# A change to a kernel

A Trainium2 kernel in raw Bass. Each change is traced through the code before it is run; then its result is given, and at the end why.

## The inputs

From the reference program:

~~~python
D_MODEL = 2048
BATCH = 1
SEQ = 256
DEPTH = 2
N_DIFF_HEADS = 4
DIFF_HEAD_DIM = 128
DIFF_V_DIM = 2 * DIFF_HEAD_DIM
N_DIFF_MAPS = 2 * N_DIFF_HEADS
Q_BLOCK = 128
N_RET_HEADS = 4
RET_KEY_DIM = 256
RET_V_DIM = 256
RET_CHUNK = 128
ROPE_BASE = 10000.0
NUM_BUCKETS = 32
MAX_DISTANCE = 128
POOL_WINDOWS = (2, 4, 8, 16)
N_POOL_GROUPS = 4
POOL_GROUP_DIM = D_MODEL // N_POOL_GROUPS
D_FF = 5632
CONV_WIDTH = 3
EPS = 1e-6
NEG_INF = -1e30
DIFF_QK_WIDTH = N_DIFF_HEADS * 2 * DIFF_HEAD_DIM
DIFF_V_WIDTH = N_DIFF_HEADS * DIFF_V_DIM
RET_QK_WIDTH = N_RET_HEADS * RET_KEY_DIM
RET_V_WIDTH = N_RET_HEADS * RET_V_DIM
IN_SPLITS = (DIFF_QK_WIDTH, DIFF_QK_WIDTH, DIFF_V_WIDTH,
             RET_QK_WIDTH, RET_QK_WIDTH, RET_V_WIDTH, RET_V_WIDTH)
IN_WIDTH = sum(IN_SPLITS)
MIX_WIDTH = DIFF_V_WIDTH + RET_V_WIDTH
N_PAR_LAYERS = (DEPTH + 1) // 2
N_POOL_LAYERS = DEPTH // 2
kernel_name = "hybrid_diffattn_retention_pool_convffn"
_drawn_inputs = setup_inputs
def setup_inputs(seed: int = 0) -> dict:
    key = jax.random.key(seed)
    ks = jax.random.split(key, 20)
    f32 = jnp.float32
    nrm = lambda k, shape, s: jax.random.normal(k, shape, f32) * s
    return {
        "x": nrm(ks[0], (BATCH, SEQ, D_MODEL), 1.0),
        "rel_bias": nrm(ks[1], (NUM_BUCKETS, N_DIFF_MAPS), 0.5),
        "mix_norm": 1.0 + nrm(ks[2], (DEPTH, D_MODEL), 0.02),
        "ffn_norm": 1.0 + nrm(ks[3], (DEPTH, D_MODEL), 0.02),
        "final_norm": 1.0 + nrm(ks[4], (D_MODEL,), 0.02),
        "w_in": nrm(ks[5], (N_PAR_LAYERS, D_MODEL, IN_WIDTH), D_MODEL ** -0.5),
        "w_out": nrm(ks[6], (N_PAR_LAYERS, MIX_WIDTH, D_MODEL), MIX_WIDTH ** -0.5),
        "lam_q1": nrm(ks[7], (N_PAR_LAYERS, DIFF_HEAD_DIM), 0.1),
        "lam_k1": nrm(ks[8], (N_PAR_LAYERS, DIFF_HEAD_DIM), 0.1),
        "lam_q2": nrm(ks[9], (N_PAR_LAYERS, DIFF_HEAD_DIM), 0.1),
        "lam_k2": nrm(ks[10], (N_PAR_LAYERS, DIFF_HEAD_DIM), 0.1),
        "diff_subln": 1.0 + nrm(ks[11], (N_PAR_LAYERS, DIFF_V_DIM), 0.02),
        "pool_w": nrm(ks[12], (N_POOL_LAYERS, N_POOL_GROUPS, POOL_GROUP_DIM, POOL_GROUP_DIM), POOL_GROUP_DIM ** -0.5),
        "pool_scale": 1.0 + nrm(ks[13], (N_POOL_LAYERS, D_MODEL), 0.02),
        "w_up": nrm(ks[14], (DEPTH, D_MODEL, 2 * D_FF), D_MODEL ** -0.5),
        "conv_w": nrm(ks[15], (DEPTH, CONV_WIDTH, 2 * D_FF), CONV_WIDTH ** -0.5),
        "conv_b": nrm(ks[16], (DEPTH, 2 * D_FF), 0.01),
        "w_down": nrm(ks[17], (DEPTH, D_FF, D_MODEL), D_FF ** -0.5),
    }
def setup_inputs(seed=0):
    import zlib
    import numpy as np
    out = dict(_drawn_inputs(seed))
    spreads = {}
    factors = {'ffn_norm': 3.319,
     'final_norm': 2.865,
     'lam_k1': 3.146,
     'lam_q2': 3.07,
     'diff_subln': 5.341,
     'pool_scale': 4.934,
     'conv_b': 6.905}
    for name, (base, spread) in spreads.items():
        noise = np.random.default_rng([zlib.crc32(name.encode()), seed]).standard_normal(out[name].shape)
        drawn = base * np.exp(spread * noise) if base else spread * noise
        out[name] = __import__('jax').numpy.asarray(drawn.astype(out[name].dtype))
    for name, factor in factors.items():
        out[name] = (out[name] * factor).astype(out[name].dtype)
    return out
~~~

## The kernel

This version passes the check below. Parts that the changes do not touch are left out, as marked.

~~~python
import math
from contextlib import ExitStack
import concourse.bass as bass
from concourse import mybir
ALU = mybir.AluOpType
ACT = mybir.ActivationFunctionType
AX = mybir.AxisListType
F32 = mybir.dt.float32
F32R = mybir.dt.float32r
P = 128
EPS = 1e-6
LAM_INIT = 0.8 - 0.6 * math.exp(-0.3 * 0)
# ... lines 13 to 16 left out
def trunk_kernel(nc, xT, rel_bias, norm_g, w_in, w_out, lam, subln, pool_w, pool_scale,
                 w_up, conv, w_down, bucket_onehot, rot_cos, rot_sin, decay, pool_matrix, ident_in, flip_in, outT):
    D, S = xT.shape
# ... lines 20 to 28 left out
    BD = rel_bias.shape[1]
    NB = rel_bias.shape[0]
    SPAN = bucket_onehot.shape[1]
    QK_SCALE = float(P) ** -0.5
    HEAD_V = 256
    GROUPS = [(0, "s"), (1024, "q"), (2048, "t"), (512, "q"), (1536, "q"), (2560, "t"),
              (3072, "q"), (4096, "q"), (5120, "t"), (3584, "q"), (4608, "q"), (5632, "t"),
              (6144, "q"), (6656, "f")]
    NG_IN = len(GROUPS)
    HALF = COLS // 2
    ACCS = [(G, 2 * half, 4 * G + 2 * half, 2) for G, (_, kind) in enumerate(GROUPS) if kind == "f" for half in range(2)]
    ACCS += [(G, 0, 4 * G, 4) for G, (_, kind) in enumerate(GROUPS) if kind != "f"]
    ACCS.sort()
    ACC_AT = {a[2]: i for i, a in enumerate(ACCS)}
    ACC_END = {a[2] + a[3] - 1: i for i, a in enumerate(ACCS)}
    ACC_OUT = [sum(2 if GROUPS[a[0]][1] in "sq" else 1 for a in ACCS[:i + 1]) for i in range(len(ACCS))]
    QUAD_GROUPS = [G for G, (_, kind) in enumerate(GROUPS) if kind == "q"]
    U_IN = 0
    U_OUT = U_IN + NG_IN * 4
    U_UP = [U_OUT + 16, 0]
    U_DN = [U_UP[0] + 8 * PAIRS, 0]
    U_POOL = U_DN[0] + DN_UNITS * DN_GROUPS
    U_UP[1] = U_POOL + 4
    U_DN[1] = U_UP[1] + 8 * PAIRS
    G_OUT = ACC_OUT[-1]
    G_UP = [G_OUT + 4, 0]
    G_DN = [G_UP[0] + 2 * PAIRS, 0]
    G_POOL = G_DN[0] + DN_GROUPS
    G_UP[1] = G_POOL + 4
    G_DN[1] = G_UP[1] + 2 * PAIRS
    DN_USES = [(DN_UNITS - s + RAW_SLOTS - 1) // RAW_SLOTS for s in range(RAW_SLOTS)]
    R_IN = [0] * 4
    R_OUT = [NG_IN] * 4
    R_UP = [[n + 4 for n in R_OUT], None]
    R_DN = [[n + 2 * PAIRS for n in R_UP[0]], None]
    R_POOL = [n + DN_GROUPS * m for n, m in zip(R_DN[0], DN_USES)]
    R_UP[1] = [n + 1 for n in R_POOL]
    R_DN[1] = [n + 2 * PAIRS for n in R_UP[1]]
    H_BASE = [0, DT, 2 * DT, 3 * DT]
    NORM_COLS = [slice(0, S + 2), slice(0, S), slice(S, S + 2), slice(0, S), slice(0, S)]
    SQ_GROUPS = [4, 4, 3, 4, 3]
    SQ_ADDS = [5, 5, 7, 5, 4]
    SQ_BASE = [sum(SQ_ADDS[:n]) for n in range(6)]
    POOL_BANKS = [4, 6, 0, 2]
    ATTN_START = (12, 16, 24, 27)
    RET_START = (39, 42, 47, 49)
    SQUARES_AT = tuple(at + 6 for at in ATTN_START) + tuple(at + 3 for at in RET_START)
    HEAD_INVERT = ((136, 137), (139, 141), (152, 153), (156, 157), (198, 199), (201, 202), (216, 217))
    HEAD_MIX = ((138, 139, 140), (143, 144, 145), (154, 155, 156), (158, 159, 160))
    RET_NORM = (200, 203, 218)
# ... lines 79 to 84 stand in the diff
    TAIL = 3
    NORM_AT = (1, 0)
    NEAR = [P + w for w in POOL_WINDOWS]
    ctx = ExitStack()
    with ctx:
        mixer = ExitStack()
        def sb(name, shape, dt=F32, stack=ctx):
            return stack.enter_context(nc.sbuf_tensor(name, shape, dt))
        x = sb("x", [P, DT, S])
        h = sb("h", [P, DT, 2 * S], F32R)
        raw = sb("raw", [P, RAW_SLOTS, KT, COLS])
        hi = sb("hi", [P, KT, COLS], F32R)
        lo = sb("lo", [P, KT, COLS], F32R)
        sqacc = sb("sqacc", [P, 4, S])
        sqt = sb("sqt", [P, 4, S])
        rstd = sb("rstd", [P, S + 2])
        rms = sb("rms", [P, S + 2])
        gains = sb("gains", [P, 5, DT])
        cw = sb("cw", [P, DEPTH, 2 * FT, 4])
        pscale = sb("pscale", [P, DT])
        pool_m = sb("pool_m", [P, 4, S + P])
        ones = sb("ones", [P, P])
        eps = sb("eps", [P, 1])
        spare = sb("spare", [P, 1])
        ident = sb("ident", [P, P])
        with mixer:
            qb = [sb(f"q{i}", [P, 4, S], stack=mixer) for i in range(2)]
            kb = [sb(f"k{i}", [P, 4, S], stack=mixer) for i in range(2)]
            vb = [sb(f"v{i}", [P, 2, COLS], stack=mixer) for i in range(2)]
            bias = sb("bias", [P, BD, S], stack=mixer)
            heads = sb("heads", [P, 8, S], stack=mixer)
            mixed = sb("mixed", [P, DT, 2 * S], F32R, stack=mixer)
            ssq = sb("ssq", [P, 4, S], stack=mixer)
            cos = sb("cos", [P, S], stack=mixer)
            sin = sb("sin", [P, S], stack=mixer)
            dec = sb("dec", [P, 4, S], stack=mixer)
            sc = sb("sc", [P, 2, 384], stack=mixer)
            am = sb("am", [P, 384], stack=mixer)
            amT = sb("amT", [P, 384], stack=mixer)
            sqo = sb("sqo", [P, 2, S], stack=mixer)
            sq_hi = sb("sq_hi", [P, S], F32R, stack=mixer)
            sq_lo = sb("sq_lo", [P, S], F32R, stack=mixer)
            ones_r = sb("ones_r", [P, P], F32R, stack=mixer)
            rot = sb("rot", [P, 3, 2, S], stack=mixer)
            mt = sb("mt", [P, 2, S], stack=mixer)
            onehot = sb("onehot", [NB + 1, SPAN], stack=mixer)
            relb = sb("relb", [NB + 1, BD], stack=mixer)
            strip = sc[0:BD, 0, :]
            lamv = sb("lamv", [P, 4], stack=mixer)
            lamp = sb("lamp", [P, 4], stack=mixer)
# ... lines 135 to 152 left out
        ps = ctx.enter_context(nc.psum_tensor("ps", [P, 8, 512], F32))
        def sem(name):
            return ctx.enter_context(nc.semaphore(name))
# ... lines 156 to 169 left out
        sq_added = sem("sq_added")
        norm_sum = sem("norm_sum")
        rms_done = sem("rms_done")
        rstd_ready = sem("rstd_ready")
        setup = sem("setup")
        strip_mm = sem("strip_mm")
        strip_sb = sem("strip_sb")
        strip_out = sem("strip_out")
        bias_in = sem("bias_in")
        sqo_folded = sem("sqo_folded")
        lam_prod = sem("lam_prod")
        lam_sum = sem("lam_sum")
        lam_exp = sem("lam_exp")
        lam_done = sem("lam_done")
        score_mm = sem("score_mm")
        biased = sem("biased")
        rowmax = sem("rowmax")
        negmaxed = sem("negmaxed")
        exped = sem("exped")
        inverted = sem("inverted")
        map1 = sem("map1")
        map2 = sem("map2")
        am_turned = sem("am_turned")
        maps_sent = sem("maps_sent")
        am_there = [sem(f"am_there{i}") for i in range(4)]
        rotA = sem("rotA")
        rotated = sem("rotated")
        rscore_mm = sem("rscore_mm")
        decayed = sem("decayed")
        head_mm = sem("head_mm")
        head_kept = sem("head_kept")
        squares_hi = sem("squares_hi")
        squares_lo = sem("squares_lo")
        ones_rounded = sem("ones_rounded")
        ssq_mm = sem("ssq_mm")
        ssq_kept = sem("ssq_kept")
        head_rms = sem("head_rms")
        head_rstd = sem("head_rstd")
        gated_r = sem("gated_r")
        ret_normed = sem("ret_normed")
        mix_f32 = sem("mix_f32")
        mix_hi = sem("mix_hi")
        mix_lo = sem("mix_lo")
        x_half = sem("x_half")
        m_turned = sem("m_turned")
        m_first = sem("m_first")
        m_in = [sem(f"m_in{i}") for i in range(4)]
        x_turned = sem("x_turned")
        half_in = sem("half_in")
        rows_turned = sem("rows_turned")
# ... lines 220 to 225 stand in the diff
        rows_out = sem("rows_out")
        quad_in = [sem(f"quad_in{i}") for i in range(4)]
        y0 = sem("y0")
        y1 = sem("y1")
        y2 = sem("y2")
        silu_done = sem("silu_done")
        gated = sem("gated")
        act_hi = sem("act_hi")
        act_lo = sem("act_lo")
        z_ready = sem("z_ready")
        pooled_mm = sem("pooled_mm")
        weighted = sem("weighted")
        x_rows = sem("x_rows")
        x_there = [sem(f"x_there{i}") for i in range(4)]
        tail_mm = sem("tail_mm")
        base_mm = sem("base_mm")
        base_ready = sem("base_ready")
        rows_added = sem("rows_added")
        rows_squared = sem("rows_squared")
        token_rms = sem("token_rms")
        token_rstd = sem("token_rstd")
        rstd_mm = sem("rstd_mm")
        rstd_copied = sem("rstd_copied")
        scaler = sem("scaler")
        columns_mm = sem("columns_mm")
        columns_out = sem("columns_out")
        out_ready = sem("out_ready")
        out_pool = sem("out_pool")
        out_done = sem("out_done")
        turned_u = sqt[:, :, :].rearrange("p q e -> p (q e)")
        quads_u = sqacc[:, :, :].rearrange("p q e -> p (q e)")
        turned_f = heads[:, 0:4, :].rearrange("p q e -> p (q e)")
        quads_f = heads[:, 4:8, :].rearrange("p q e -> p (q e)")
        turned_v = yv[:, :, :].rearrange("p q e -> p (q e)")
        quads_v = yg[:, :, :].rearrange("p q e -> p (q e)")
        turned_m = qb[0][:, :, :].rearrange("p q e -> p (q e)")
        quads_m = qb[1][:, :, :].rearrange("p q e -> p (q e)")
        x_turned_rows = yv[:, :, :].rearrange("p q e -> p (q e)")
        x_tok = x[:, 12:16, :].rearrange("p q e -> p (q e)")
        y_tok = u[:, :, :].rearrange("p (t k) s -> p t (k s)", t=2)
        LAST_BANK = 4 - 4 * ((G_DN[1] + 3) % 2)
        token = [slice(t * P, (t + 1) * P) for t in range(2)]
        RSTD_BANKS = ((5 - LAST_BANK, 3 + LAST_BANK),
                      (2 + LAST_BANK, 4 - LAST_BANK))
        def tail_weights(i):
            if i == TAIL - 1:
                return hi, lo
            return h[:, 8 * i:8 * i + KT, :], h[:, 8 * i + KT:8 * i + 2 * KT, :]
        rstd_b = rstd[:, 0:S]
        rstd_2 = rstd_b.unsqueeze(1).to_broadcast([P, 2, S])
        rstd_4 = rstd_b.unsqueeze(1).to_broadcast([P, 4, S])
        def acc_banks(i):
            return ps[:, 2 * (i % 2):2 * (i % 2) + 2, :]
        def by_block(view):
            return view.rearrange("p t (b s) -> p t b s", b=2)
        def mirrored(view):
            return by_block(view)[:, :, :, ::-1]
        def acc_out(i):
            G, t, _, _ = ACCS[i]
            return gate[:, 4 * (G - 12) + t:4 * (G - 12) + t + 2, :]
        def wide_bank(G):
            return 4 - 4 * (G % 2)
        def x_piece(n, kt):
            return x_in[n] if kt == KT - 1 else x_tile[3 * n + kt]
        def w_piece(n, kt):
            return raw_full[n] if kt == KT - 1 else w_tile[3 * n + kt]
        block = ctx.enter_context(nc.Block())
        @block.sync
        def _(sp):
            def unit(view, k0, cols, u, slot, first):
                if first is not None:
                    sp.wait_ge(lo_done, first)
                sp.dma_start(raw[:, slot], view[:, k0:k0 + KT, cols]).then_inc(raw_full[slot], 16)
            def tiles(w):
# ... lines 300 to 313 stand in the diff
                        sp.wait_ge(am_turned, a + 1)
                        for q in range(4):
                            if a:
                                sp.wait_ge(am_there[q], 16 * a)
                        sp.dma_start(maps, am_blocks[:, :]).then_inc(maps_sent, 16)
                    if n == at + 8:
                        sp.wait_ge(maps_sent, 16 * (a + 1))
                        if a:
                            sp.wait_ge(head_mm, a)
                        for q in range(4):
                            there = amT[q * TURN:(q + 1) * TURN, :].rearrange("f (b x) -> f b x", b=4)
                            here = maps.rearrange("(b f) (q x) -> q f b x", b=4, q=4)[q]
                            sp.dma_start(there, here).then_inc(am_there[q], 16)
            win = tiles(w_in[0])
            for n in range(U_OUT):
                c, kind = GROUPS[n // 4]
                move_maps(n)
                move_quads(n)
                if kind == "f":
                    c += HALF * (n % 4 // 2)
                    sp.wait_ge(lo_done, KT * (n - 3))
                    sp.dma_start(raw[:, n % 4].rearrange("p k (a c) -> p (k a) c", a=2),
                                 win[:, 8 * (n % 2):8 * (n % 2) + 8, c:c + HALF]).then_inc(raw_full[n % 4], 16)
# ... lines 337 to 346 stand in the diff
                if n < 2:
                    for kt in range(KT):
                        t = 4 * n + kt
                        if t > 1:
                            sp.dma_start(x[:, t], tiles(xT)[:, t]).then_inc(x_piece(n, kt), 16)
                        sp.dma_start(raw[:, n, kt], win[:, t, c:c + COLS]).then_inc(w_piece(n, kt), 16)
                        if not t:
                            sp.dma_start(x[:, t], tiles(xT)[:, t]).then_inc(x_piece(n, kt), 16)
                    continue
                if n < 4:
                    sp.dma_start(x[:, 4 * n:4 * n + 4], tiles(xT)[:, 4 * n:4 * n + 4]).then_inc(x_in[n], 16)
                    for kt in range(KT):
                        sp.dma_start(raw[:, n, kt], win[:, 4 * n + kt, c:c + COLS]).then_inc(w_piece(n, kt), 16)
                    continue
                unit(win, 4 * (n % 4), slice(c, c + COLS), n, n % 4, KT * (n - 3) if n >= 4 else None)
                if n == 4:
                    for dst, src in CONSTS:
                        sp.dma_start(dst, src).then_inc(c_in, 16)
            wout = tiles(w_out[0])
            for n in range(16):
# ... lines 367 to 376 stand in the diff
                if l == 1:
                    for g in range(4):
                        unit(tiles(pool_w[0, g]), 0, slice(0, COLS), U_POOL + g, g, free_at(U_POOL, g))
                wup, wdn = tiles(w_up[l]), tiles(w_down[l])
                def up_units(i):
                    for gt in range(2):
                        for j in range(UP_UNITS):
                            n = U_UP[l] + 4 * gt + j
                            unit(wup, KT * j, bass.ds(i * COLS + gt * FF, COLS), n, j, i * (8 * KT) + KT * (n - 3))
                up_units(0)
                sp.wait_ge(evacuated, G_UP[l] + 1)
                for b in range(4):
                    for q in range(4):
                        sp.dma_start(quads_v[q * TURN:(q + 1) * TURN, b * S:(b + 1) * S],
                                     turned_v[b * TURN:(b + 1) * TURN, q * S:(q + 1) * S]).then_inc(v_there[b], 16)
                with sp.Fori(1, PAIRS) as i:
                    up_units(i)
                def down_unit(g, j):
                    unit(wdn, KT * j, bass.ds(g * COLS, COLS), U_DN[l], j % 4,
                         g * (DN_UNITS * KT) + free_at(U_DN[l], j))
                if l == 1:
                    for g in range(2):
                        for j in range(DN_UNITS):
                            down_unit(g, j)
                            if g == 1 and j == 4:
                                sp.wait_ge(x_rows, 1)
                                for b in range(4):
                                    for q in range(4):
                                        sp.dma_start(x_tok[b * TURN:(b + 1) * TURN, q * S:(q + 1) * S],
                                                     x_turned_rows[q * TURN:(q + 1) * TURN, b * S:(b + 1) * S]
                                                     ).then_inc(x_there[b], 16)
                with sp.Fori(2 * l, DN_GROUPS) as g:
                    for j in range(DN_UNITS):
                        down_unit(g, j)
            out_k = outT.rearrange("(k p) s -> p k s", p=P)
            def rows_out_of(t, g):
                src = yg[:, :, token[t]] if g == 3 else x[:, 4 * g:4 * g + 4, token[t]]
                sp.dma_start(out_k[:, 4 * g:4 * g + 4, token[t]], src).then_inc(out_done, 16)
            for t in range(2):
                sp.wait_ge(out_ready, 2 * t + 1)
                rows_out_of(t, 0)
                sp.wait_ge(out_ready, 2 * t + 2)
                rows_out_of(t, 1)
                sp.wait_ge(out_pool, t + 1)
                rows_out_of(t, 2)
                if not t:
                    sp.wait_ge(columns_out, 4)
                    rows_out_of(0, 3)
            sp.wait_ge(out_done, 16 * 8)
        @block.tensor
        def _(pe):
# ... lines 428 to 560 left out
            def attend(a):
# ... lines 562 to 567 left out
                rows = amT[:, :].rearrange("p (b c s) -> p c b s", b=4, c=3)[:, :, ::-1, ::-1]
                for t in range(2):
                    c = slice((a % 2) * HEAD_V + t * P, (a % 2) * HEAD_V + (t + 1) * P)
                    o = ps[:, 7, t * S:(t + 1) * S]
                    pe.matmul(o[:, 0:P], v[:, 0, c], rows[:, 2], start=t == 0, stop=True,
                              skip_group_check=True)
                    pe.matmul(o[:, P:2 * P], v[:, 0, c], rows[:, 0], start=False, stop=False, skip_group_check=True)
                    mm = pe.matmul(o[:, P:2 * P], v[:, 1, c], rows[:, 1], start=False, stop=True,
# ... lines 576 to 621 left out
            for n in range(U_OUT):
                G, j = divmod(n, 4)
                if n in ACC_AT:
                    i = ACC_AT[n]
                    if i >= 2 and ACCS[i - 2][0] in QUAD_GROUPS:
                        pe.wait_ge(rows_turned, QUAD_GROUPS.index(ACCS[i - 2][0]) + 1)
# ... lines 628 to 635 left out
                if GROUPS[G][1] in "tq":
                    token_unit(n, acc_banks(i), j == 0, j == 3, j, beside)
                elif GROUPS[G][1] == "f":
# ... lines 639 to 654 left out
            for g in range(4):
                G = G_OUT + g
                pe.wait_ge(evacuated, G - 1)
# ... lines 658 to 660 left out
                for j in range(4):
                    def mixed_tile(kt, j=j):
                        pe.wait_ge(mix_lo, (KT * j + kt) // 2 + 1)
                    if g < 2:
                        token_unit(U_OUT + 4 * g + j, ps[:, wide_bank(G):wide_bank(G) + 2, :], j == 0, j == 3, j,
                                   mixed_tile if g == 0 else None, mixed)
                    else:
                        wide_unit(U_OUT + 4 * g + j, 0, wide_bank(G), j == 0, j == 3, lambda kt: mixed[:, KT * j + kt, :],
                                  None, opening(j))
            for l in range(DEPTH):
# ... lines 671 to 699 left out
                def up(i, first):
                    for gt in range(2):
                        G = G_UP[l] + gt
                        pe.wait_ge(evacuated, i * 2 + G - (2 if first and gt == 0 and l == 1 else 1))
                        for j in range(UP_UNITS):
                            def split(kt):
                                pe.wait_ge(h_lo, H_BASE[2 * l + 1] + KT * j + kt + 1)
                            token_unit(U_UP[l] + 4 * gt + j, ps[:, wide_bank(G):wide_bank(G) + 2, :], j == 0,
# ... lines 708 to 716 left out
                for g in range(DN_GROUPS):
                    G = G_DN[l] + g
                    pe.wait_ge(evacuated, G - 1)
                    for j in range(DN_UNITS):
                        n, whole = U_DN[l] + DN_UNITS * g + j, j == DN_UNITS - 1
                        pe.wait_ge(act_lo, l * PAIRS + j + 1)
                        if l == 1 and g == DN_GROUPS - 1 and j == DN_UNITS - TAIL:
                            pe.wait_ge(act_lo, (l + 1) * PAIRS)
                            tail_units(n, ps[:, wide_bank(G):wide_bank(G) + 2, :], wide_bank(G + 1))
                            break
                        if l == 1 or g < DN_GROUPS - 1:
                            token_unit(n, ps[:, wide_bank(G):wide_bank(G) + 2, :], j == 0, whole, j, None, act)
                        else:
                            wide_unit(n, 0, wide_bank(G), j == 0, whole, lambda kt: act[:, KT * j + kt, :], None, opening(j))
        @block.scalar
        def _(sc_e):
# ... lines 733 to 916 left out
            def rows_away(Gv):
                sc_e.wait_ge(evacuated, Gv + 1)
                sc_e.dma_start(bounce, turned_u).then_inc(rows_out, 16)
            def quads_back(past, kt):
                if kt == 1:
                    sc_e.wait_ge(rows_out, past)
                for q in ((), (0, 1), (2,), (3,))[kt]:
                    there = quads_u[q * TURN:(q + 1) * TURN, :].rearrange("f (b e) -> f b e", b=4)
                    here = bounce.rearrange("(b f) (q e) -> q f b e", b=4, q=4)[q]
                    sc_e.dma_start(there, here).then_inc(quad_in[q], 16)
# ... lines 927 to 933 left out
            for l in range(DEPTH):
# ... lines 935 to 965 left out
                def up_windows(i, kind, peel):
                    for j in range(UP_UNITS):
                        n = U_UP[l] + 4 * kind + j
                        spread = None
                        if l == 0 and kind == 0 and j == 1 and peel:
                            spread = h_spread(3, 1, G_UP[0])
                        if j == 0 and not peel:
                            spread = lambda kt: conv0(i * 2 + (l * 2 * PAIRS - 2 + kind), i - 1, l, kind, [kt])
                        if j == 2 and not peel:
                            spread = lambda kt: quads_back(i * 32 + 16 * (l * (2 * PAIRS - 1) + kind - 1), kt)
                        if l == 1 and kind == 0 and j == 0 and peel:
                            spread = first_h
                        if l == 1 and kind == 0 and j in (1, 2) and peel:
                            spread = h_spread(j + 1, 3, G_POOL + j + 2)
                        w_hi(n, i * (8 * KT), j, (i * 2 + (R_UP[l][j] + kind + 1)) * 16, spread)
# ... lines 981 to 1085 left out
        def _(ve):
# ... lines 1087 to 1106 left out
                    ve.tensor_tensor(sqt[:, 0:2, :], sqt[:, 0:2, :], sqt[:, 2:4, :], ALU.add).then_inc(sq_added, 1)
                if step == 1:
                    ve.wait_ge(sq_added, SQ_BASE[3] - 2)
                    ve.tensor_tensor(sqt[:, 0, :], sqt[:, 0, :], sqt[:, 1, :], ALU.add).then_inc(sq_added, 1)
                if step == 2:
                    ve.wait_ge(sq_added, SQ_BASE[3] - 1)
                    ve.tensor_tensor(sqacc[:, 0, :], sqacc[:, 0, :], sqt[:, 0, :], ALU.add).then_inc(sq_added, 1)
            def h_lo_group(n, g, gain, ms=range(4)):
                for m in ms:
                    t = 4 * g + m
                    ve.wait_ge(h_hi, H_BASE[n] + t + 1)
                    ve.scalar_tensor_tensor(h[:, t, S:2 * S], x[:, t, :], gains[:, gain, t:t + 1],
                                            h[:, t, 0:S].bitcast(F32), ALU.mult, ALU.subtract).then_inc(h_lo, 1)
            def invert(n, kt=None):
                w = NORM_COLS[n]
                if kt is None:
                    ve.wait_ge(rms_done, n + 1)
                else:
                    if kt == 0:
                        ve.wait_ge(rms_done, n + 1)
                    w = slice(kt * (S // 4), (kt + 1) * (S // 4) + (w.stop - S if kt == 3 else 0))
                ins = ve.reciprocal(rstd[:, w], rms[:, w])
                if kt is None or kt == 3:
                    ins.then_inc(rstd_ready, 1)
            def take_out(i):
                G, t, n, units = ACCS[i]
                acc = acc_banks(i)
                kind = GROUPS[G][1]
                if kind == "t":
                    ve.wait_ge(w_used, KT * (n + units))
                    for t in range(2):
                        last = ve.tensor_scalar(vb[G // 3 % 2][:, t, :], acc[:, t, :], rstd[:, S + t:S + t + 1], None, ALU.mult)
                    last.then_inc(evacuated, 1)
                    return
                if G >= 12:
                    ve.wait_ge(biased, 8)
                dst = acc_out(i)
                halves = sum(GROUPS[a[0]][1] == "f" for a in ACCS[:i + 1])
                ve.wait_ge(half_in, halves)
                ve.tensor_tensor(dst, dst, acc[:, :, S:2 * S], ALU.add).then_inc(half_sum, 1)
                ve.wait_ge(half_sum, halves)
                ve.tensor_tensor(dst, dst, rstd_2, ALU.mult).then_inc(evacuated, 1)
            def turn_first_rows():
                ve.wait_ge(w_used, KT * 4)
                rows = acc_banks(0).rearrange("p t (m q f) -> p q (t m) f", m=4, q=4)
                ve.transpose(turned_f.rearrange("p (q k s) -> p q k s", q=4, k=8), rows).then_inc(first_turned, 1)
            def turn_rows(G):
                ve.wait_ge(w_used, KT * (4 * G + 4))
                rows = acc_banks(ACC_AT[4 * G]).rearrange("p t (m q f) -> p q (t m) f", m=4, q=4)
                ve.transpose(turned_u.rearrange("p (q k s) -> p q k s", q=4, k=8), rows).then_inc(rows_turned, 1)
# ... lines 1157 to 1165 stand in the diff
                dst = gate[:, 0:4, :] if G == 12 else (qb, kb)[G % 3][G // 3 % 2][:, :, :]
                for t in ts:
                    quads = (quads_u if G else quads_f).rearrange("p (b t m s) -> p t m b s", b=4, t=2, m=4)[:, t]
                    r = rstd[:, t * P:(t + 1) * P].rearrange("p (b s) -> p b s", b=4).unsqueeze(1).to_broadcast([P, 4, 4, TURN])
                    out = mirrored(dst)[:, :, t, :] if G in (0, 3) else dst[:, :, t * P:(t + 1) * P]
                    ve.tensor_tensor(out.rearrange("p m (b s) -> p m b s", b=4), quads, r, ALU.mult).then_inc(evacuated, 1)
            def softmax_front(a):
                ve.wait_ge(score_mm, a + 1)
                if a == 0:
                    ve.wait_ge(bias_in, 16)
                else:
                    ve.wait_ge(map2, 2 * a)
                ve.scalar_tensor_tensor(sc[:, :, 0:S], ps[:, 4:6, 0:S], QK_SCALE, bias[:, 2 * a:2 * a + 2, :],
                                        ALU.mult, ALU.add).then_inc(biased, 1)
                ve.scalar_tensor_tensor(sc[:, :, S:S + P], ps[:, 4:6, S:S + P], QK_SCALE, bias[:, 2 * a:2 * a + 2, P:2 * P],
                                        ALU.mult, ALU.add).then_inc(biased, 1)
                ve.wait_ge(biased, 2 * a + 2)
                ve.tensor_reduce(mx[:, 0:2], sc[:, :, 0:S], AX.X, ALU.max).then_inc(rowmax, 1)
                ve.tensor_reduce(mx[:, 2:4], sc[:, :, S:S + P], AX.X, ALU.max).then_inc(rowmax, 1)
                ve.wait_ge(rowmax, 2 * a + 2)
                ve.tensor_scalar(negmx[:, :], mx[:, :], -1.0, None, ALU.mult).then_inc(negmaxed, 1)
            def softmax_back(a):
                ve.wait_ge(exped, 4 * a + 4)
                ve.reciprocal(rden[:, :], den[:, :]).then_inc(inverted, 1)
                ve.wait_ge(inverted, 2 * a + 1)
                if a == 0:
                    ve.wait_ge(lam_done, 2)
                ve.tensor_scalar(rden[:, 1:4:2], rden[:, 1:4:2], lamv[:, 0:1], None, ALU.mult).then_inc(inverted, 1)
                ve.wait_ge(inverted, 2 * a + 2)
                if a:
                    ve.wait_ge(am_turned, a)
                for b, cols in enumerate((slice(0, S), slice(S, S + P))):
                    ve.tensor_scalar(am[:, cols], sc[:, 0, cols], rden[:, 2 * b:2 * b + 1], None, ALU.mult).then_inc(map1, 1)
                ve.wait_ge(map1, 2 * a + 2)
                for b, cols in enumerate((slice(0, S), slice(S, S + P))):
                    ve.scalar_tensor_tensor(am[:, cols], sc[:, 1, cols], rden[:, 2 * b + 1:2 * b + 2], am[:, cols],
                                            ALU.mult, ALU.add).then_inc(map2, 1)
            def turn_maps(a):
                ve.wait_ge(map2, 2 * (a + 1))
                if a:
                    ve.wait_ge(maps_sent, 16 * a)
                ve.transpose(am_blocks[:, :].rearrange("p (q c s) -> p q c s", q=4, c=3),
                             am[:, :].rearrange("p (c q f) -> p q c f", c=3, q=4)).then_inc(am_turned, 1)
            def fold_head(n):
                ve.wait_ge(head_kept, 2 * (n + 1))
                ve.tensor_tensor(sqo[:, 0, :], sqo[:, 0, :], sqo[:, 1, :], ALU.add).then_inc(sqo_folded, 1)
            def split_squares(n):
                ve.wait_ge(squares_hi, n + 1)
                ve.tensor_tensor(sq_lo[:, :], sqo[:, 0, :], sq_hi[:, :].bitcast(F32), ALU.subtract).then_inc(squares_lo, 1)
            def keep_ssq(n):
# ... lines 1216 to 1236 left out
                hs = heads[:, 2 * (n - 4):2 * (n - 4) + 2, :]
                r = ssq[:, n - 4, :].unsqueeze(1).to_broadcast([P, 2, S])
                ve.tensor_tensor(hs, hs, r, ALU.mult).then_inc(ret_normed, 1)
            def mix_ret(n):
                i = n - 4
                ve.wait_ge(ret_normed, i + 1)
                ve.wait_ge(mix_lo, n)
                ve.wait_ge(gated_r, i // 2 + 1)
                ve.tensor_tensor(mt[:, :, :], heads[:, 2 * i:2 * i + 2, :], gate[:, 2 * i:2 * i + 2, :],
                                 ALU.mult).then_inc(mix_f32, 2)
            def mixed_lo(n):
                ve.wait_ge(mix_hi, n + 1)
                ve.wait_ge(mix_f32, 2 * (n + 1))
                ve.tensor_tensor(mixed[:, 2 * n:2 * n + 2, S:2 * S], mt[:, :, :], mixed[:, 2 * n:2 * n + 2, 0:S].bitcast(F32),
                                 ALU.subtract).then_inc(mix_lo, 1)
            def decay_scores(r):
                ve.wait_ge(rscore_mm, r + 1)
                ve.wait_ge(head_mm, 4 + r)
                if r == 0:
                    ve.wait_ge(map2, 8)
                    ve.wait_ge(table_in, 16 * N_TABLE)
                ve.tensor_tensor(sc[:, 0, 0:S], ps[:, 4, 0:S], dec[:, r, :], ALU.mult).then_inc(decayed, 1)
                ve.tensor_tensor(sc[:, 0, S:S + P], ps[:, 4, S:S + P], dec[:, r, 0:P], ALU.mult).then_inc(decayed, 1)
            def rotate(n, step):
                buf = (qb, kb)[n % 2][n // 2]
                first = buf[:, :, :].rearrange("p (i f) s -> p f i s", f=2)[:, 0]
                second = buf[:, :, :].rearrange("p (i f) s -> p f i s", f=2)[:, 1]
                c = cos[:, :].unsqueeze(1).to_broadcast([P, 2, S])
                d = sin[:, :].unsqueeze(1).to_broadcast([P, 2, S])
                if step == 0:
                    ve.wait_ge(table_in, 16 * N_TABLE)
                    ve.wait_ge(evacuated, 10 + 5 * (n // 2) + (2, 4)[n % 2])
                    if n:
                        ve.wait_ge(rotated, n)
                    ve.tensor_tensor(rot[:, 0], first, c, ALU.mult)
                if step == 1:
                    ve.tensor_tensor(rot[:, 1], second, d, ALU.mult)
                if step == 2:
                    ve.tensor_tensor(rot[:, 2], first, d, ALU.mult)
                if step == 3:
                    ve.tensor_tensor(second, second, c, ALU.mult).then_inc(rotA, 1)
                if step == 4:
                    ve.wait_ge(rotA, n + 1)
                    ve.tensor_tensor(first, rot[:, 0], rot[:, 1], ALU.subtract)
                if step == 5:
                    ve.tensor_tensor(second, rot[:, 2], second, ALU.add).then_inc(rotated, 1)
            def turn_mixed(g):
                ve.wait_ge(w_used, KT * (U_OUT + 4 * (g + 1)))
                b = wide_bank(G_OUT + g)
                rows = ps[:, b:b + 2, :].rearrange("p t (m q f) -> p q (t m) f", m=4, q=4)
# ... lines 1287 to 1293 stand in the diff
            def add_mixed(g):
                ve.wait_ge(w_used, KT * (U_OUT + 4 * (g + 1)))
                b, xs = wide_bank(G_OUT + g), x[:, 4 * g:4 * g + 4, :]
                ve.tensor_tensor(xs, ps[:, b:b + 4, 0:S], xs, ALU.add).then_inc(x_half, 1)
                ve.wait_ge(x_half, g - 1)
                ve.tensor_tensor(xs, ps[:, b:b + 4, S:2 * S], xs, ALU.add).then_inc(evacuated, 1)
            ve.memset(ones[:, :], 1.0).then_inc(setup, 1)
            ve.memset(eps[:, :], EPS).then_inc(setup, 1)
            ve.memset(relb[NB:NB + 1, :], 1.0).then_inc(setup, 1)
            ve.wait_ge(setup, 1)
            ve.tensor_copy(ones_r[:, :], ones[:, :]).then_inc(ones_rounded, 1)
            for n in range(4):
                for kt in range(KT):
                    w_lo(n, 0, n, [kt])
                    h_lo_group(0, n, 0, [kt])
            def beside_lo(n):
                def between(kt):
                    for head, unit_n in enumerate(SQUARES_AT):
                        if (n, kt) == (unit_n, 0):
                            split_squares(head)
                        if (n, kt) == ((unit_n, 3) if head == 3 else (unit_n + 1, 0)):
                            keep_ssq(head)
                    if n == 5 and kt == 2:
                        add_squares(0, 1)
                    if n == 6 and kt == 0:
                        add_squares(0, 2)
                    if n == 6 and kt == 2:
                        add_squares(0, 3)
                    if n == 8:
                        invert(0, kt)
                    if n == 9 and kt < 2:
                        scale_quads(0, [kt])
                    if n % 4 == 3 and (n - 7) // 4 in QUAD_GROUPS and n != 47 and kt in (1, 2):
                        scale_quads((n - 7) // 4, [kt - 1])
                    for i, steps in enumerate(HEAD_INVERT):
                        if 4 * n + kt in steps:
                            invert_part(i, steps.index(4 * n + kt))
                    for i, (at, _, low) in enumerate(HEAD_MIX):
                        if 4 * n + kt == low:
                            mixed_lo(i)
                        if 4 * n + kt == at:
                            mix_attn(i)
                    for i, at in enumerate(RET_NORM):
                        if 4 * n + kt == at:
                            norm_ret(4 + i)
                    for i, steps in enumerate(ROTATE_AT):
                        for step, at in enumerate(steps):
                            if 4 * n + kt == at:
                                rotate(i, step)
                return between
            for n in range(4, U_OUT):
# ... lines 1345 to 1355 left out
                if n - 1 in ACC_END and n > 4:
                    if (n - 1) // 4 in QUAD_GROUPS:
# ... lines 1358 to 1418 left out
            def turn_first(l):
# ... lines 1420 to 1423 left out
                rows = ps[:, b:b + 2, :].rearrange("p t (m q f) -> p q (t m) f", m=4, q=4)
                ve.transpose(turned_v.rearrange("p (q k s) -> p q k s", q=4, k=8), rows).then_inc(evacuated, 1)
            def scale_first_up(l, t):
# ... lines 1427 to 1430 left out
                quads = quads_v.rearrange("p (b t m s) -> p t m b s", b=4, t=2, m=4)[:, t]
                out = u[:, :, t * P:(t + 1) * P].rearrange("p m (b s) -> p m b s", b=4)
                r = rstd[:, t * P:(t + 1) * P].rearrange("p (b s) -> p b s", b=4).unsqueeze(1).to_broadcast([P, 4, 4, TURN])
                scaled = ve.tensor_tensor(out, quads, r, ALU.mult)
                if t:
                    scaled.then_inc(u_ready, 1)
            def turn_up(unit_end, Gp):
                ve.wait_ge(w_used, unit_end)
                b = wide_bank(Gp)
                rows = ps[:, b:b + 2, :].rearrange("p t (m q f) -> p q (t m) f", m=4, q=4)
                ve.transpose(turned_u.rearrange("p (q k s) -> p q k s", q=4, k=8), rows).then_inc(evacuated, 1)
            def scale_turned(q, past):
# ... lines 1443 to 1445 left out
                for t in range(2):
                    quads = quads_u.rearrange("p (b t m s) -> p t m b s", b=4, t=2, m=4)[:, t]
                    out = u[:, :, t * P:(t + 1) * P].rearrange("p m (b s) -> p m b s", b=4)
                    r = rstd[:, t * P:(t + 1) * P].rearrange("p (b s) -> p b s", b=4).unsqueeze(1).to_broadcast([P, 4, 4, TURN])
                    scaled = ve.tensor_tensor(out, quads, r, ALU.mult)
# ... lines 1451 to 1473 left out
            def turn_down(l, g, step):
                ve.wait_ge(w_used, KT * (U_DN[l] + DN_UNITS * (g + 1)))
                b, tok, feat = wide_bank(G_DN[l] + g), step // 4 * TURN, step % 4 * TURN
                rows = ps[tok:tok + TURN, b:b + 2, :].rearrange("p t (m f) -> p t m f", m=4)[:, :, :, feat:feat + TURN]
                cols = u[feat:feat + TURN, :, :].rearrange("p m (t s) -> p t m s", t=2)[:, :, :, tok:tok + TURN]
                ve.transpose(cols, rows).then_inc(x_turned, 1)
# ... lines 1480 to 1606 left out
            def add_rows(t):
                ve.wait_ge(tail_mm, t + 1)
                rows = ps[:, wide_bank(G_DN[1] + 3) + t, :].rearrange("p (m q c) -> p q m c", m=4, q=4)
                old = x_tok.rearrange("p (q m t c) -> p t q m c", q=4, m=4, t=2)[:, t]
                ve.tensor_tensor(y_tok[:, t, :].rearrange("p (m q c) -> p q m c", m=4, q=4), rows, old,
# ... lines 1612 to 1671 left out
def kernel(**inputs):
# ... lines 1673 to 1677 left out
    S = a["x"].shape[1]
# ... lines 1679 to 1706 left out
    for name, v in arrays.items():
        v = np.ascontiguousarray(v)
        feed[f"in_{name}"] = v
        args.append(nc.dram_tensor(f"in_{name}", v.shape, mybir.dt.from_np(v.dtype), kind="ExternalInput").ap())
    out = nc.dram_tensor("out_T", (a["x"].shape[2], S), F32, kind="ExternalOutput").ap()
# ... lines 1712 to 1714 left out
~~~

## The check

Each version is built for the chip and then run in the instruction-level simulator with its race detector on. The run must end, and the outputs must be finite and agree with the reference within bounds. A version can fail by a data race, a semaphore race, a deadlock, NaN or inf, wrong values, a read of memory that it has not written, or a refusal by the build. The simulator fills memory that was never written with NaN and refuses most reads of bytes that still belong to an earlier tile. The race detector takes semaphore waits and drains, with what follows from them, as order. Queue order serves between TensorE's matmuls and transposes, except in the row-tile case below; on another engine it does not order a compute instruction's write after an earlier compute instruction's read, whatever the distance. It also counts as data races, when nothing orders them, two engines on one PSUM bank and 32-partition quadrant, reads included; two matmuls from different row tiles of one tiling mode into one bank and quadrant; and two Pool instructions in which different Q7 cores both read or both write the same 16 partitions, the cores being counted from each operand's start partition. A wait on an engine's compute instruction covers its earlier compute instructions. Most reads of SBUF or PSUM bytes last written under another tensor's name are refused, padding included.

## Change 1, to the kernel above

~~~diff
--- before.py
+++ after.py
@@ -79,6 +79,7 @@
     ROTATE_AT = ((129, 130, 131, 133, 134, 135), (145, 146, 147, 148, 149, 150),
                  (176, 177, 178, 179, 181, 182), (188, 188, 189, 189, 191, 191))
     bounce = nc.dram_tensor("turned_rows", (P, 4 * S), F32, kind="Internal").ap()
+    row_store = nc.dram_tensor("row_store", (P, 4 * S), F32, kind="Internal").ap()
     maps = nc.dram_tensor("turned_maps", (P, 384), F32, kind="Internal").ap()
     scratch = nc.dram_tensor("bias_strip", (BD, SPAN), F32, kind="Internal").ap()
     TURN = 32
@@ -220,6 +221,7 @@
         quad_there = [sem(f"quad_there{i}") for i in range(4)]
         half_sum = sem("half_sum")
         u_ready = sem("u_ready")
+        rows_sent = sem("rows_sent")
         first_turned = sem("first_turned")
         first_there = [sem(f"first_there{i}") for i in range(4)]
         v_there = [sem(f"v_there{i}") for i in range(4)]
@@ -300,14 +302,23 @@
                 return w.rearrange("(k p) f -> p k f", p=P)
             def free_at(u, j):
                 return KT * (u + (min(j - 2, 0) if j < RAW_SLOTS else j - 3))
+            def send_rows(rows, there=None, fetched=0):
+                for q in range(4):
+                    if fetched:
+                        sp.wait_ge(there[q], 16 * fetched)
+                sp.dma_start(row_store, rows).then_inc(rows_sent, 16)
+            def fetch_quads(sent, quads, there):
+                sp.wait_ge(rows_sent, 16 * sent)
+                for q in range(4):
+                    sp.dma_start(quads[q * TURN:(q + 1) * TURN, :].rearrange("f (b e) -> f b e", b=4),
+                                 row_store.rearrange("(b f) (q e) -> q f b e", b=4, q=4)[q]).then_inc(there[q], 16)
             def move_quads(n):
                 for k, G in enumerate(QUAD_GROUPS):
                     if n == 4 * G + 8:
                         sp.wait_ge(rows_turned, k + 1)
-                        for b in range(4):
-                            for q in range(4):
-                                sp.dma_start(quads_u[q * TURN:(q + 1) * TURN, b * S:(b + 1) * S],
-                                             turned_u[b * TURN:(b + 1) * TURN, q * S:(q + 1) * S]).then_inc(quad_there[b], 16)
+                        send_rows(turned_u, quad_there if k else first_there, k or 1)
+                    if n == 4 * G + 9:
+                        fetch_quads(k + 2, quads_u, quad_there)
             def move_maps(n):
                 for a, at in enumerate(ATTN_START):
                     if n == at + 7:
@@ -337,10 +348,9 @@
                     continue
                 if n == 8:
                     sp.wait_ge(first_turned, 1)
-                    for b in range(4):
-                        for q in range(4):
-                            sp.dma_start(quads_f[q * TURN:(q + 1) * TURN, b * S:(b + 1) * S],
-                                         turned_f[b * TURN:(b + 1) * TURN, q * S:(q + 1) * S]).then_inc(first_there[b], 16)
+                    send_rows(turned_f)
+                if n == 9:
+                    fetch_quads(1, quads_f, first_there)
                 if n == 17:
                     for dst, src in TABLES:
                         sp.dma_start(dst, src).then_inc(table_in, 16)
@@ -367,10 +377,9 @@
                 g = n // 4
                 if n in (8, 12):
                     sp.wait_ge(m_turned, n // 4 - 1)
-                    for b in range(4):
-                        for q in range(4):
-                            sp.dma_start(quads_m[q * TURN:(q + 1) * TURN, b * S:(b + 1) * S],
-                                         turned_m[b * TURN:(b + 1) * TURN, q * S:(q + 1) * S]).then_inc(m_in[b], 16)
+                    send_rows(turned_m, m_in if n == 12 else quad_there, 1 if n == 12 else len(QUAD_GROUPS))
+                if n in (9, 13):
+                    fetch_quads(len(QUAD_GROUPS) + n // 4, quads_m, m_in)
                 move_quads(U_OUT + n)
                 unit(wout, 4 * (n % 4), slice(g * COLS, (g + 1) * COLS), U_OUT + n, n % 4, KT * (U_OUT + n - 3))
             for l in range(DEPTH):
@@ -1157,9 +1166,9 @@
             def scale_quads(G, ts=range(2)):
                 for b in range(4):
                     if G:
-                        ve.wait_ge(quad_there[b], 64 * (QUAD_GROUPS.index(G) + 1))
+                        ve.wait_ge(quad_there[b], 16 * (QUAD_GROUPS.index(G) + 1))
                     else:
-                        ve.wait_ge(first_there[b], 64)
+                        ve.wait_ge(first_there[b], 16)
                 ve.wait_ge(rstd_ready, 1)
                 if G == 12:
                     ve.wait_ge(biased, 8)
@@ -1287,7 +1296,7 @@
                 ve.transpose(turned_m.rearrange("p (q k s) -> p q k s", q=4, k=8), rows).then_inc(m_turned, 1)
             def add_turned_mixed(g, t):
                 for q in range(4):
-                    ve.wait_ge(m_in[q], 64 * (g + 1))
+                    ve.wait_ge(m_in[q], 16 * (g + 1))
                 quads = quads_m.rearrange("p (b t m s) -> p t m b s", b=4, t=2, m=4)[:, t]
                 xs = x[:, 4 * g:4 * g + 4, t * P:(t + 1) * P].rearrange("p m (b s) -> p m b s", b=4)
                 ve.tensor_tensor(xs, quads, xs, ALU.add).then_inc(evacuated if t else m_first, 1)
~~~

### Trace

Step 1. The hunks, in the diff's order.
- Setup: a new Internal DRAM tensor `row_store`, (128, 1024) F32.
- Semaphores: one more, `rows_sent`.
- SP helpers: `send_rows` copies a turned buffer to `row_store`; `fetch_quads` makes four DMAs back, one per q. `move_quads` sends at n = 4G+8 and fetches at 4G+9. It touches `turned_u` (sqt), `quads_u` (sqacc), `quad_there` and `first_there`.
- Input units 8 and 9: `turned_f` is sent and `quads_f` fetched (both in heads).
- Output units 8, 9, 12, 13: `turned_m` is sent and `quads_m` fetched (qb[0], qb[1]), with `m_in`.
- Vector waits: 64 becomes 16 on `quad_there`, `first_there` and `m_in`.

Step 2. Is the permutation the same? The removed code sets quads[q*32+f, b*256+e] from turned[b*32+f, q*256+e]. The send keeps rows as they are. The fetch reads `row_store.rearrange("(b f) (q e) -> q f b e", b=4, q=4)[q]`, which is element (b*32+f, q*256+e), into `quads[q * TURN:(q + 1) * TURN, :]` viewed as f b e, which is (q*32+f, b*256+e). For q=3, f=31, b=3, e=255 both sides name row 127, column 1023. The values agree.

Step 3. Are the operands legal? The SBUF side has partitions only in dim 0 (32 of them), with b and e inside the row, so the Trainium skill's SBUF rule that partitions come from dim 0 alone is met. The stepped (b f) split lies on the DRAM side. Dtypes match (F32), so no cast is asked of SP. The last dim is a contiguous run of 256, far below the descriptor limit. `turned_f` and the others are flat contiguous views of [128, 1024], equal in shape to `row_store`.

Step 4. Do the `rows_sent` counts match? Enumerating GROUPS, `QUAD_GROUPS` is [1, 3, 4, 6, 7, 9, 10, 12], eight entries. Sends in SP order: n=8 (first, count 1); n=12, 20, 24, 32, 36, 44, 48 (counts 2 to 8); n=56 through `move_quads(U_OUT + 0)` (count 9); then output units 8 (count 10) and 12 (count 11). Fetches ask 1; then k+2 = 2 to 9, the last at output unit 1 through `move_quads(57)`; then `len(QUAD_GROUPS) + n // 4` = 8+2 = 10 at 9 and 8+3 = 11 at 13. Every fetch asks for exactly the send just before it, and only one send is in flight at a time. The full 16 is waited, which the skill's DMA page makes the sign that all data landed.

Step 5. Can a send overwrite `row_store` while a fetch still reads it? Send at n=12 has k=0, so `quad_there if k else first_there, k or 1` waits all four `first_there` for 16. Send k=3 (n=32) waits all four `quad_there` for 48, and three fetches have been issued by then. Send k=7 waits 112. Output unit 8 waits `quad_there` at 16*8 = 128, reached by the eighth fetch. Output unit 12 waits `m_in` at 16. Each wait covers the four fetches last issued, so no DRAM write meets an unfinished read.

Step 6. Read after write through DRAM: queue order does not order two DMAs, but `sp.wait_ge(rows_sent, 16 * sent)` stands before the fetches. The send covers all 128 by 1024 elements, so no byte is read unwritten.

Step 7. Does a Vector rewrite of `turned_u` race the send? Removed DMAs told Vector through `quad_there` that reads were over. Now a fetch is issued only after `rows_sent` is met, and Vector waits all four `quad_there` at 16*(index+1). G=1 scales at n=11; the turn for G=3 needs w_used 64 and so comes behind unit 15. The send's read precedes the fetch, which precedes Vector's wait. The same chain covers `turned_f` and `turned_m`. The call sites of `turn_mixed` and `add_turned_mixed` are left out.

Step 8. Does a fetch overwrite `quads_u` while the previous scaling reads it? SP passed `rows_turned >= k+1` one unit earlier. That increment belongs to a Vector transpose; a wait on it covers the earlier `scale_quads`, where that precedes it. G=3 scales at n=19, and the turn of G=4 needs unit 19 finished on the PE, so it follows. The site for G=10 (`n != 47`) is left out.

Step 9. Could delaying the fetch past one unit close a cycle? For G=1, Vector waits at n=11 for a fetch that SP issues after unit 12, and unit 12 needs `lo_done` 4*9 = 36, units 0 to 8. Vector has split 0 to 10 by then. For G=3, Vector waits at 19; SP must pass unit 20, asking 4*17 = 68, units 0 to 16. For G=12, Vector waits at 55; output unit 0 asks 4*53. For the first group, Vector waits at 9 and unit 8 asks 20, units 0 to 4.

Step 10. Do other SP waits now stand in front of a fetch? `move_maps` waits at n = 19, 20, 23, 24, 31, 32, 34, 35. The fetches lie at 9, 13, 21, 25, 33, 37, 45, 49, 57. None coincide, and those at 20, 24 and 32 already stood before the quad DMAs. The `m_in` path adds output unit 8, asking `lo_done` 4*(56+5), units 0 to 60. Output unit 12 asks units 0 to 64. Vector's additions come after `turn_mixed`, which needs PE units to 59 and 63; their exact place is left out, and a cycle needs an addition before unit 60 or 64 is split.

Step 11. Are the new semaphore thresholds met once only? Each `there[q]` gets one 16 per fetch, and the next fetch of that semaphore comes after the SP wait on its predecessor. All printed 64s for the three families are changed. One more semaphore is small against the 256 on the core, of which some are reserved, though the total cannot be formed from the page.

Step 12. Nothing found fails. The riskiest new access is the rewriting of `row_store` by the next send, closed by `sp.wait_ge(there[q], 16 * fetched)`. What remains is unprinted: the Vector call sites for G=10 and the mixed additions. The forecast is a pass.

Verdict before the run: it passes the check (chance of passing: 87 in 100).

### Result

The version passed the check.

## Why change 1 passed

A near version failed with a data race:

~~~text
RaceCondition: Single-core race (core 0)
WRITE(row_store) without proper synchronization with prior op READ(row_store) that updates first_there0 to 16, but this WRITE only waited on first_there0 >= 0. Both are SDMA packets (numbered per (queue, engine) ring, over the whole run, in the order their producers registered them): prior is packets on HWDGE queue of SP (qSPDynamicHW) engines 0,1,2,3,4,5,6,7,8,9,10,11,12,13,14,15 (#36 on engine 0); current is packets on HWDGE queue of SP (qSPDynamicHW) engines 0,1,2,3,4,5,6,7,8,9,10,11,12,13,14,15 (#43 on engine 0): the two DMAs spray these bytes over their engines differently (or the simulat [cut]
[cut]
~~~

From that version to this one:

~~~diff
--- before.py
+++ after.py
@@ -303,5 +303,8 @@
             def free_at(u, j):
                 return KT * (u + (min(j - 2, 0) if j < RAW_SLOTS else j - 3))
-            def send_rows(rows):
+            def send_rows(rows, there=None, fetched=0):
+                for q in range(4):
+                    if fetched:
+                        sp.wait_ge(there[q], 16 * fetched)
                 sp.dma_start(row_store, rows).then_inc(rows_sent, 16)
             def fetch_quads(sent, quads, there):
@@ -314,5 +317,5 @@
                     if n == 4 * G + 8:
                         sp.wait_ge(rows_turned, k + 1)
-                        send_rows(turned_u)
+                        send_rows(turned_u, quad_there if k else first_there, k or 1)
                     if n == 4 * G + 9:
                         fetch_quads(k + 2, quads_u, quad_there)
@@ -375,5 +378,5 @@
                 if n in (8, 12):
                     sp.wait_ge(m_turned, n // 4 - 1)
-                    send_rows(turned_m)
+                    send_rows(turned_m, m_in if n == 12 else quad_there, 1 if n == 12 else len(QUAD_GROUPS))
                 if n in (9, 13):
                     fetch_quads(len(QUAD_GROUPS) + n // 4, quads_m, m_in)
~~~

The place most open to breakage is the reuse of the single DRAM buffer `row_store`. A `send_rows` overwrites bytes that the four DMAs of the preceding `fetch_quads` may still be reading, all on SP's queue.

The near version's message names such a pair: WRITE(row_store) after the READ that takes `first_there0` to 16, with only `first_there0 >= 0` waited. That is the send at n=12 after the fetch at n=9.

The SP waits before that send do not cover the fetch. `rows_turned` at 1 comes from Vector's `turn_rows(1)`, which waits for `w_used` 32 and stands before Vector's unit 9. Units 10 and 11 ask `lo_done` 28 and 32, that is splits of units 0 to 7, while `scale_quads(0, [kt])`, which waits on `first_there`, stands at Vector's unit 9.

The call `send_rows(turned_u, quad_there if k else first_there, k or 1)` puts `sp.wait_ge(there[q], 16 * fetched)` in front, for all four semaphores. The deciding rule is on the Trainium skill's DMA page: nothing orders DMAs across the 16 engines, and the ordering a kernel author has is the completion semaphore. The page does promise finished reads within one queue of one engine, but the message, before it is cut, gives a different spray of these bytes over the engines as one of its alternatives.

The return direction is closed by `sp.wait_ge(rows_sent, 16 * sent)`.

The trace in hindsight. The forecast was right. Step 5 decided it: it asked whether a send can overwrite `row_store` during a fetch and closed that with the wait the near version lacks, at the very pair the message names (n=12, `first_there`).

The recount agrees: eight quad groups, sends at 8, 12, 20, 24, 32, 36, 44, 48, 56 and output units 8 and 12, fetch counts 1 to 11, and waits of 48, 112 and 128.

Steps 7, 8 and 10 left open the Vector call sites for G=10 and the mixed additions. The pass settles for the simulator that these neither race nor deadlock; a chip was not run.

To carry over. When direct copies are replaced by a round trip through one reused DRAM buffer, check that each new write waits, directly or through an engine that has waited, for the completion of every DMA that last read the buffer, even on the same issuing queue unless the read and the write of each byte lie on one ring (one queue of one DMA engine), as well as that each read waits for its write.
